# A change to a kernel

A Trainium2 kernel in Tile. Each change is traced through the code before it is run; then its result is given, and at the end why.

## The inputs

From the reference program:

~~~python
D_MODEL = 1024
BATCH = 1
SEQ = 256
DEPTH = 2
CHUNK = 64
Q_BLOCK = 128
EPS = 1e-6
GLA_HEADS = 4
GLA_DK = 64
GLA_DV = 128
GLA_RANK = 16
GLA_TAU = 16.0
DSA_HEADS = 4
DSA_HD = 128
IDX_HEADS = 8
IDX_HD = 64
TOPK_MAX = 256
DIFF_HEADS = 4
DIFF_HD = 64
BR_W = 512
N_BRANCH = 3
SIZES = [
    GLA_HEADS * GLA_DK, GLA_HEADS * GLA_DK, GLA_HEADS * GLA_DV, GLA_RANK, BR_W,
    DSA_HEADS * DSA_HD, DSA_HEADS * DSA_HD, DSA_HEADS * DSA_HD,
    IDX_HEADS * IDX_HD, IDX_HD, IDX_HEADS, BR_W,
    DIFF_HEADS * 2 * DIFF_HD, DIFF_HEADS * 2 * DIFF_HD, DIFF_HEADS * 2 * DIFF_HD, BR_W,
    N_BRANCH * D_MODEL,
]
N_IN = int(sum(SIZES))
SPLIT_AT = [int(s) for s in np.cumsum(SIZES)[:-1]]
kernel_name = "hybrid_gla_dsa_diff_chunk_causal"
F32 = jnp.float32
_drawn_inputs = setup_inputs
def setup_inputs(seed: int = 0) -> dict:
    key = jax.random.key(seed)
    ks = jax.random.split(key, 16)
    nrm = jax.random.normal
    L = DEPTH
    return {
        "x": nrm(ks[0], (BATCH, SEQ, D_MODEL), F32),
        "norm_g": 1.0 + 0.02 * nrm(ks[1], (L, D_MODEL), F32),
        "w_in": nrm(ks[2], (L, D_MODEL, N_IN), F32) * D_MODEL ** -0.5,
        "gla_wa2": nrm(ks[3], (L, GLA_RANK, GLA_HEADS * GLA_DK), F32) * GLA_RANK ** -0.5,
        "gla_ba": 1.0 + 0.1 * nrm(ks[4], (L, GLA_HEADS * GLA_DK), F32),
        "gla_norm_g": 1.0 + 0.02 * nrm(ks[5], (L, GLA_DV), F32),
        "dsa_qn_g": 1.0 + 0.02 * nrm(ks[6], (L, DSA_HD), F32),
        "dsa_kn_g": 1.0 + 0.02 * nrm(ks[7], (L, DSA_HD), F32),
        "diff_qn_g": 1.0 + 0.02 * nrm(ks[8], (L, DIFF_HD), F32),
        "diff_kn_g": 1.0 + 0.02 * nrm(ks[9], (L, DIFF_HD), F32),
        "diff_lq1": 0.1 * nrm(ks[10], (L, DIFF_HD), F32),
        "diff_lk1": 0.1 * nrm(ks[11], (L, DIFF_HD), F32),
        "diff_lq2": 0.1 * nrm(ks[12], (L, DIFF_HD), F32),
        "diff_lk2": 0.1 * nrm(ks[13], (L, DIFF_HD), F32),
        "w_br": nrm(ks[14], (L, N_BRANCH, BR_W, D_MODEL), F32) * BR_W ** -0.5,
        "w_out": nrm(ks[15], (L, D_MODEL, D_MODEL), F32) * D_MODEL ** -0.5,
    }
def setup_inputs(seed=0):
    import zlib
    import numpy as np
    out = dict(_drawn_inputs(seed))
    spreads = {}
    factors = {'gla_norm_g': 5.429,
     'dsa_qn_g': 8.0,
     'dsa_kn_g': 8.0,
     'diff_qn_g': 6.161,
     'diff_kn_g': 6.248,
     'diff_lq1': 3.288,
     'diff_lk1': 4.727,
     'diff_lq2': 8.0,
     'diff_lk2': 8.0}
    for name, (base, spread) in spreads.items():
        noise = np.random.default_rng([zlib.crc32(name.encode()), seed]).standard_normal(out[name].shape)
        drawn = base * np.exp(spread * noise) if base else spread * noise
        out[name] = __import__('jax').numpy.asarray(drawn.astype(out[name].dtype))
    for name, factor in factors.items():
        out[name] = (out[name] * factor).astype(out[name].dtype)
    return out
~~~

## The kernel

This version passes the check below. Parts that the changes do not touch are left out, as marked.

~~~python
import math
from contextlib import ExitStack
import concourse.bass as bass
import concourse.tile as tile
from concourse import mybir
from concourse._compat import with_exitstack
F32 = mybir.dt.float32
F32R = mybir.dt.float32r
BF16 = mybir.dt.bfloat16
AF = mybir.ActivationFunctionType
OP = mybir.AluOpType
AX = mybir.AxisListType.X
PSUM = bass.MemoryType.PSUM
L, T, D, BR = 2, 256, 1024, 512
P = 128
NOSYNC = mybir.DependencyInfo(mybir.DependencyClass.NoSync, mybir.DependencyReason.DATA)
CH = 512
KD8 = D // P
EPS = 1e-6
SMALL = 104
TOPK = 64
HALVES = ((slice(0, 64), slice(64, 128)), (slice(64, 128), slice(0, 64)))
NEG = -1e30
MASKED = -3.0e38
TAKEN = -3.4028234e38
COL = dict(gq=0, gk=256, gv=512, ga=1024, gz=1040, bq=1552, bk=2064, bv=2576, iq=3088, ik=3600,
           iw=3664, bz=3672, cq=4184, ck=4696, cv=5208, cz=5720, gate=6232)
PAIRS = {"A": ("gate2", "gate3"), "B": ("gate5", "gate1")}
ORDER = ["bq", "cq", "ck", "gate4", "cz", "bk", "cv", "gq", "iq", "B1", "gv", "B5", "bv", "B2", "B6", "gz", "B4",
         "A1", "A5", "B3", "bz", "gate0", "B7", "A2", "A6", "p20", "p00", "A4", "p21", "A3", "A7", "p10", "p01",
         "p11", "out00", "out10", "out01", "out11"]
NAMES = [n for c in ORDER if c[0] not in PAIRS for n in (c,)] + [n for c in PAIRS.values() for n in c]
def units_of(c):
    return 2 if c[0] == "p" or c.startswith("out") else 4
UNIT, NUNIT = {}, 0
for _c in NAMES:
    UNIT[_c] = NUNIT
    NUNIT += units_of(_c)
PLAN, USE = [], {}
BLOCKS = {"1": (0, 0), "2": (0, 2), "3": (1, 2)}
SUMS = {"5": "t1", "6": "t2", "4": "t4", "7": "t3"}
def plan():
    for c in ORDER:
        if c[0] not in PAIRS:
            entries = [("unit", UNIT[c] + i) for i in range(units_of(c))]
        elif c[1] in BLOCKS:
            n, a = BLOCKS[c[1]]
            entries = [("unit", UNIT[PAIRS[c[0]][n]] + a + i) for i in range(2)]
        else:
            entries = [(SUMS[c[1]], c[0], i) for i in range(2)]
        USE[c] = list(range(len(PLAN), len(PLAN) + len(entries)))
        PLAN.extend(entries)
plan()
NPLAN = len(PLAN)
SUMS_AHEAD, SUMS_ADD = {"t1": 12, "t3": 12}, 4
POOL_LO = []
def columns(*widths):
    at, res = 0, {}
    for name, w in widths:
        res[name] = (at, at + w)
        at += w
    return res, at
PK, NPK = columns(("ind", 2), ("qg", L), ("kg", L), ("dqg", L), ("dkg", L), ("glag", L * P))
PT, NPT = columns(("m0", P), ("m1", P), ("lam", L * 4 * 64))
HOLD = 3
MERGE_WAIT = 0
WARM = 14
AHEAD1 = (0, 2)
Y = dict(sm0=0, qk0=1, qk=3, dsa0=6, dec0=7, diff0=0, gla0=0, att0=6, top=1,
         blog=12, bpT=11, by=14, clog=4, cpT=2, cy=2, za=17, q2=5, st=30, go=9, sums=0)
BUFS = dict(w2=8, kp=28, w4=8, ev=2, raw=4, wt=5, ahead=21)
@with_exitstack
def trunk(ctx: ExitStack, tc: tile.TileContext, x0, x1, units, wsmall, pack, ptmp, wa2b, out):
    nc = tc.nc
    V, A, G = nc.vector, nc.scalar, nc.gpsimd
    class Tensor:
        chained, last = False, None
        def put(self, i):
            if not self.chained:
                self.last = i
            elif self.last is not None:
                tc.add_manual_dep(i.ins, self.last.ins.name, NOSYNC, reason="order")
            return i
        def matmul(self, *a, **k):
            return self.put(nc.tensor.matmul(*a, **k))
        def transpose(self, *a, **k):
            return self.put(nc.tensor.transpose(*a, **k))
    TE = Tensor()
    cp = ctx.enter_context(tc.tile_pool(name="cp", bufs=1))
    wp = ctx.enter_context(tc.tile_pool(name="wp", bufs=1))
    sp = ctx.enter_context(tc.tile_pool(name="sp", bufs=1))
    pp = ctx.enter_context(tc.tile_pool(name="pp", bufs=4, space=PSUM))
    cnt = [0]
    def nm(s):
        cnt[0] += 1
        return f"{s}_{cnt[0]}"
    def w2(shape, dt=F32, n="w2"):
        return sp.tile(shape, dt, tag="w2", bufs=BUFS["w2"], name=nm(n))
    def ev(shape, dt=F32, n="ev"):
        return sp.tile(shape, dt, tag="ev", bufs=BUFS["ev"], name=nm(n))
    def kp(shape, dt=F32, n="kp"):
        return sp.tile(shape, dt, tag="kp", bufs=BUFS["kp"], name=nm(n))
    def w4(shape, dt=F32, n="w4"):
        return sp.tile(shape, dt, tag="w4", bufs=BUFS["w4"], name=nm(n))
    def tiny(w, n="t"):
        return sp.tile([P, w], F32, tag="tiny", bufs=24, name=nm(n))
    def pj(shape, n="pj"):
        return pp.tile(shape, F32, tag="pj", bufs=4, name=nm(n))
    def at(shape, n="at"):
        return pp.tile(shape, F32, tag="at", bufs=4, name=nm(n))
    half = cp.tile([P, 16], F32, name="half")
    warm = cp.tile([P, 16], F32, name="warm")
    hTh = cp.tile([P, KD8, T], F32R, name="hTh")
    hTl = cp.tile([P, KD8, T], F32R, name="hTl")
    xe = cp.tile([P, D + P + L * KD8], F32, name="xe")
    xs = (xe[:, :D], cp.tile([P, D], F32, name="x"))
    HV = [slice(h * 512, h * 512 + 512) for h in range(2)]
    ident, gT = xe[:, D:D + P], xe[:, D + P:]
    pk = cp.tile([P, NPK], F32, name="pk")
    wah = cp.tile([P, L, 256], F32R, name="wah")
    wal = cp.tile([P, L, 256], F32R, name="wal")
    def pkc(name, a=0, b=None):
        s, e = PK[name]
        return pk[:, s + a:(e if b is None else s + b)]
    def ptc(pt, name, a=0, b=None):
        s, e = PT[name]
        return pt[:, s + a:(e if b is None else s + b)]
    class Stream:
        def __init__(self):
            self.raws, self.made, self.splits, self.after, self.sums = [], [], {}, {}, {}
        def hold(self, j, evac):
            if j in self.splits:
                for a, b in zip(self.splits[j], evac):
                    if b is not None:
                        tc.add_manual_dep(a.ins, b.ins.name, NOSYNC, reason="order")
            else:
                self.after[j] = evac
        def load(self):
            j = len(self.raws)
            l, (what, *arg) = j // NPLAN, PLAN[j % NPLAN]
            if what != "unit":
                self.raws.append(self.sums[l, "t3" if what == "t3" else "t1", *arg])
                return
            raw = wp.tile([P, 1024], F32, tag="raw", bufs=BUFS["raw"], name=nm("raw"))
            self.loaded = nc.sync.dma_start(raw, units[l * NUNIT + arg[0]])
            self.raws.append(raw)
        def add(self, l, what, pair, i):
            one, two = PAIRS[pair]
            u = l * NUNIT + (UNIT[two] + 2 if what in ("t2", "t3") else UNIT[one] + (2 if what == "t4" else 0))
            G.dma_start(self.sums[l, "t3" if what == "t3" else "t1", pair, i], units[u + i], accum_op=OP.add)
        def begin_sums(self, j):
            for what, ahead in SUMS_AHEAD.items():
                for n, adds in ((j + ahead, False), (j + ahead - SUMS_ADD, True)):
                    if n >= L * NPLAN or PLAN[n % NPLAN][0] != what:
                        continue
                    l, (_, pair, i) = n // NPLAN, PLAN[n % NPLAN]
                    if adds:
                        self.add(l, what, pair, i)
                    else:
                        t = self.sums[l, what, pair, i] = w4([P, 1024], F32, "sum")
                        order(nc.sync.dma_start(t, units[l * NUNIT + UNIT[PAIRS[pair][1]] + i]), self.loaded)
        def tiles(self):
            hi = wp.tile([P, 1024], F32R, tag="whi", bufs=BUFS["wt"], name=nm("whi"))
            lo = wp.tile([P, 1024], F32R, tag="wlo", bufs=BUFS["wt"], name=nm("wlo"))
            self.made.append((hi.rearrange("p (k n) -> p k n", k=2), lo.rearrange("p (k n) -> p k n", k=2)))
            return hi, lo
        def split(self):
            j = len(self.made)
            self.begin_sums(j)
            raw, (hi, lo) = self.raws[j], self.tiles()
            what, *arg = PLAN[j % NPLAN]
            a = A.activation(hi, raw, AF.Copy)
            if j % NPLAN in POOL_LO:
                self.splits[j] = (a,)
                for h in HV:
                    G.tensor_sub(lo[:, h], raw[:, h], hi[:, h].bitcast(F32))
            else:
                self.splits[j] = (a, V.tensor_sub(lo, raw, hi.bitcast(F32)))
            if what in ("t1", "t2"):
                self.add(j // NPLAN, "t2" if what == "t1" else "t4", *arg)
            if j in self.after:
                self.hold(j, self.after[j])
        def need(self, i, ahead=None):
            ahead = BUFS["ahead"] if ahead is None else ahead
            while len(self.made) < min(L * NPLAN, i + 1 + ahead):
                if len(self.raws) == len(self.made):
                    self.load()
                self.split()
            return self.made[i]
    ws = Stream()
    class Flow:
        def __init__(self):
            self.tasks, self.done = [], set()
        def start(self, gen, wait, need=()):
            self.tasks.append([wait, set(need), gen])
        def pump(self):
            for task in list(self.tasks):
                if not task[1] <= self.done:
                    continue
                if task[0] > 0:
                    task[0] -= 1
                    continue
                TE.chained = True
                try:
                    task[0] = next(task[2]) - 1
                except StopIteration:
                    self.tasks.remove(task)
                TE.chained = False
        def until(self, marks):
            while not marks <= self.done:
                self.pump()
    flow = Flow()
    def mm3(ps, lh, ll, rh, rl, first, last):
        TE.matmul(ps, lh, rh, start=first, stop=False)
        TE.matmul(ps, lh, rl, start=False, stop=False)
        TE.matmul(ps, ll, rh, start=False, stop=last)
    def rstd(ss, n, dim):
        v, r = tiny(n, "v"), tiny(n, "r")
        G.tensor_scalar(v, ss, 1.0 / dim, EPS, op0=OP.mult, op1=OP.add)
        G.tensor_tensor(r, v, half[:, :n], op=OP.pow)
        return r
    def split(ps, shape, n, mk=None):
        mk = mk or w2
        hi, lo = mk(shape, F32R, n + "h"), mk(shape, F32R, n + "l")
        A.activation(hi, ps, AF.Copy)
        V.tensor_sub(lo, ps, hi.bitcast(F32))
        return hi, lo
    ss = [cp.tile([P, 2], F32, name=f"ss{t}") for t in range(2)]
    def order(a, b):
        tc.add_manual_dep(a.ins, b.ins.name, NOSYNC, reason="order")
    def sumsq_v(t, hf):
        junk = w2([P, 512], F32, "junk")
        xh = xs[t][:, HV[hf]]
        return V.tensor_tensor_reduce(junk, xh, xh, scale=1.0 / D, scalar=0.0, op0=OP.mult, op1=OP.add,
                               accum_out=ss[t][:, hf:hf + 1])
    def sumsq(t, hf):
        junk = w2([P, 512], BF16, "junk")
        return A.activation(junk, xs[t][:, HV[hf]], AF.Square, scale=1.0 / math.sqrt(D), accum_out=ss[t][:, hf:hf + 1])
    def norm_scale(t):
        v, r = tiny(1, "v"), tiny(1, "r")
        a = V.scalar_tensor_tensor(v, ss[t][:, 0:1], EPS, ss[t][:, 1:2], op0=OP.add, op1=OP.add)
        return r, a, G.tensor_tensor(r, v, half[:, :1], op=OP.pow)
    def norm_half(t, hf, r, on_act=False):
        ps = [at([P, 2, P], "hps") for _ in range(2)]
        h = w2([P, 512], F32, "h")
        x = xs[t][:, HV[hf]]
        a = A.activation(h, x, AF.Copy, scale=r) if on_act else V.tensor_scalar_mul(h, x, r)
        for j in range(4):
            TE.transpose(ps[j % 2][:, j // 2], h[:, j * P:(j + 1) * P], ident)
        return ps, a
    def evac(l, t, k, ps):
        tt = slice(t * P, t * P + P)
        g = gT[:, l * KD8 + k:l * KD8 + k + 1]
        src = ps[k // 4][k % 2][:, k % 4 // 2]
        return (A.activation(hTh[:, k, tt], src, AF.Copy, scale=g),
                V.scalar_tensor_tensor(hTl[:, k, tt], src, g, hTh[:, k, tt].bitcast(F32),
                                       op0=OP.mult, op1=OP.subtract))
    def norm_in(l, t):
        r, v, _ = norm_scale(t)
        if t == 0:
            ws.hold(l * NPLAN + 1, (None, v))
        ps = [norm_half(t, hf, r, t in (0,))[0] for hf in range(2)]
        for k in range(KD8):
            e = evac(l, t, k, ps)
        if t == 0:
            ws.hold(l * NPLAN + HOLD, e)
        return e
    def project(jobs):
        for ps, lhs, u, r, nk, ts in jobs:
            for i in r:
                wh, wl = ws.need(u[i])
                for kk in range(2):
                    k = 2 * i + kk
                    for t in ts:
                        mm3(ps[t], *lhs(k, t), wh[:, kk], wl[:, kk], k == 0, k == nk - 1)
                    flow.pump()
    def hT(k, t):
        return hTh[:, k, t * P:(t + 1) * P], hTl[:, k, t * P:(t + 1) * P]
    def accs(c):
        return [pj([P, CH], c) for _ in range(2)]
    def use(l, key):
        return [l * NPLAN + i for i in USE[key]]
    def proj(c, u, lhs=hT):
        ps = accs(c)
        project([(ps, lhs, u, range(len(u)), 2 * len(u), (0, 1))])
        return ps
    def proj_first(l):
        p0, p1 = accs(ORDER[0]), accs(ORDER[1])
        u0, u1 = use(l, ORDER[0]), use(l, ORDER[1])
        n = AHEAD1[l > 0]
        project([(p0, hT, u0, range(4), KD8, (0,)), (p1, hT, u1, range(n), KD8, (0,)),
                 (p0, hT, u0, range(4), KD8, (1,))])
        yield p0
        project([(p1, hT, u1, range(n), KD8, (1,)), (p1, hT, u1, range(n, 4), KD8, (0, 1))])
        yield p1
    def headnorm(ps, nh, dh):
        sq = ev([P, CH], F32, "sq")
        A.activation(sq, ps, AF.Square)
        ss = tiny(nh, "ss")
        V.tensor_reduce(ss, sq.rearrange("p (h d) -> p h d", h=nh), axis=AX, op=OP.add)
        r = rstd(ss, nh, dh)
        n = ev([P, CH], F32, "qn")
        V.tensor_tensor(n.rearrange("p (h d) -> p h d", h=nh), ps.rearrange("p (h d) -> p h d", h=nh),
                        r.unsqueeze(2).to_broadcast([P, nh, dh]), op=OP.mult)
        return n
    def transposed(n):
        ps = at([P, 4, P], "qkT")
        for b in range(4):
            TE.transpose(ps[:, b], n[:, b * P:(b + 1) * P], ident)
        return ps
    def qkT(n, gain, hi, lo):
        ps = transposed(n)
        A.activation(hi, ps, AF.Copy, scale=gain)
        V.scalar_tensor_tensor(lo, ps, gain, hi.bitcast(F32), op0=OP.mult, op1=OP.subtract)
    def silu2(ps, n):
        th = ev([P, CH], F32, "th")
        A.activation(th, ps, AF.Tanh, scale=0.5)
        o = kp([P, CH], F32, n)
        V.scalar_tensor_tensor(o, th, 1.0, ps, op0=OP.add, op1=OP.mult)
        return o
    def yT(y):
        ps = at([P, 4, P], "yT")
        for b in range(4):
            TE.transpose(ps[:, b], y[:, b * P:(b + 1) * P], ident)
        return [[a[:, k] for k in range(4)] for a in split(ps, [P, 4, P], "yT", kp)]
    m01 = cp.tile([P, 2, P], F32R, name="m01")
    gains = cp.tile([P, 2 * L], F32, name="gains")
    nlam = cp.tile([P, L], F32, name="nlam")
    def constants():
        nc.sync.dma_start(pk, pack)
        pt = w4([P, NPT], F32, "pt")
        nc.sync.dma_start(pt, ptmp)
        wa = w2([P, L, 256], F32, "wa")
        nc.sync.dma_start(wa, wa2b)
        A.activation(wah, wa, AF.Copy)
        V.tensor_sub(wal, wa, wah.bitcast(F32))
        A.activation(m01[:, 0], ptc(pt, "m0"), AF.Copy)
        A.activation(m01[:, 1], ptc(pt, "m1"), AF.Copy)
        V.tensor_scalar_mul(gains[:, :L], pkc("qg"), 1.0 / math.sqrt(128.0))
        V.tensor_scalar_mul(gains[:, L:], pkc("dqg"), 0.125)
        for l in range(L):
            li = 0.8 - 0.6 * math.exp(-0.3 * l)
            e = tiny(2, "lame")
            for i in range(2):
                pr = sp.tile([P, 64], F32, tag="lamp", bufs=2, name=nm("lamp"))
# ... lines 346 to 352 left out
            V.tensor_scalar_add(nlam[:, l:l + 1], d, -li)
    idle = w2([P, CH], BF16, "idle")
    V.memset(idle, 0.0)
    ps = pj([P, CH], "idle")
    for _ in range(WARM):
        TE.matmul(ps, idle[:, :P], idle, start=True, stop=True)
    G.memset(half, -0.5)
    A.activation(warm, half, AF.Tanh)
    nc.sync.dma_start(xe, x0)
    for _ in range(3):
        ws.load()
    nc.sync.dma_start(xs[1], x1)
    ws.load()
    last = {}
    def chain(e, ins):
        if e in last:
            order(ins, last[e])
        last[e] = ins
    wt = [ws.tiles() for _ in range(4)]
    def hi(j, h, e):
        c, dst, src = slice(512 * h, 512 * h + 512), wt[j][0], ws.raws[j]
        chain(e, A.activation(dst[:, c], src[:, c], AF.Copy) if e == "A" else G.tensor_copy(dst[:, c], src[:, c]))
    def lo(j, h, e):
        c, (a, b) = slice(512 * h, 512 * h + 512), wt[j]
        chain(e, (V if e == "V" else G).tensor_sub(b[:, c], ws.raws[j][:, c], a[:, c].bitcast(F32)))
    def scale(t):
        r, a, b = norm_scale(t)
        chain("V", a)
        chain("G", b)
        return r
    def scaled(t, r):
        res = []
        for hf in range(2):
            ps, a = norm_half(t, hf, r)
            chain("V", a)
            res.append(ps)
        return res
    def evacs(t, ps, *ks):
        for k in ks:
            a, b = evac(0, t, k, ps)
            chain("A", a)
            chain("V", b)
    chain("A", sumsq(0, 0))
    chain("V", sumsq_v(0, 1))
    hi(0, 0, "A")
    hi(0, 1, "A")
    hps = scaled(0, scale(0))
    lo(0, 0, "V")
    evacs(0, hps, 0, 1)
    lo(0, 1, "V")
    evacs(0, hps, 2, 3)
    hi(1, 0, "A")
    lo(1, 0, "V")
    hi(1, 1, "A")
    evacs(0, hps, 4)
    lo(1, 1, "V")
    evacs(0, hps, 5)
    hi(2, 0, "A")
    lo(2, 0, "V")
    hi(2, 1, "A")
    lo(2, 1, "V")
    chain("A", sumsq(1, 0))
    evacs(0, hps, 6, 7)
    chain("V", sumsq_v(1, 1))
    hi(3, 0, "A")
    r = scale(1)
    lo(3, 0, "V")
    hi(3, 1, "A")
    hps = scaled(1, r)
    lo(3, 1, "V")
    evacs(1, hps, *range(KD8))
    ws.hold(4, (last["A"], last["V"]))
    merged = []
    for l in range(L):
        li = 0.8 - 0.6 * math.exp(-0.3 * l)
        yTs = {}
        small = []
        bqT = [(kp([P, 4, P], F32R, "bqh"), kp([P, 4, P], F32R, "bql")) for _ in range(2)]
        bkT = (w4([P, 4, T], F32R, "bkh"), w4([P, 4, T], F32R, "bkl"))
        tts = [slice(t * P, t * P + P) for t in range(2)]
        def cq_task(mark, ps, dst):
            n = headnorm(ps, 8, 64)
            yield Y["qk"]
            ps, gain = transposed(n), gains[:, L + l:L + l + 1]
            for c, (own, other) in enumerate(HALVES):
                A.activation(dst[c][own], ps[own], AF.Copy, scale=gain[own])
            for c, (own, other) in enumerate(HALVES):
                V.scalar_tensor_tensor(dst[c][other], ps[own], gain[own], dst[c][own].bitcast(F32),
                                       op0=OP.mult, op1=OP.subtract)
            flow.done.add(mark)
        def ck_task(mark, ps, tt):
            n = headnorm(ps, 8, 64)
            yield Y["qk"]
            ps, gain = transposed(n), pkc("dkg", l, l + 1)
            for c, (own, other) in enumerate(HALVES):
                A.activation(ckT[c][own, :, tt], ps[own], AF.Copy, scale=gain[own])
                V.scalar_tensor_tensor(ckT[2 + c][own, :, tt], ps[own], gain[own], ckT[c][own, :, tt].bitcast(F32),
                                       op0=OP.mult, op1=OP.subtract)
                A.activation(ckT[c][other, :, tt], ps[own], AF.Copy, scale=gain[own])
            flow.done.add(mark)
        def qk_task(mark, ps, nh, dh, gain, hi, lo):
            n = headnorm(ps, nh, dh)
            yield Y["qk"]
            qkT(n, gain, hi, lo)
            flow.done.add(mark)
        smT = (sp.tile([P, T], F32R, tag="smh", bufs=1, name=nm("smh")),
               sp.tile([P, T], F32R, tag="sml", bufs=1, name=nm("sml")))
        ikT = (sp.tile([P, T], F32R, tag="ikh", bufs=1, name=nm("ikh")),
               sp.tile([P, T], F32R, tag="ikl", bufs=1, name=nm("ikl")))
        iws = sp.tile([P, 2, 8], F32, tag="iws", bufs=4, name=nm("iws"))
        def load_small():
            wsr = w4([P, KD8 * SMALL], F32, "wsr")
            nc.sync.dma_start(wsr, wsmall[l])
            for h in range(2):
                r = wsr[:, h * 4 * SMALL:(h + 1) * 4 * SMALL]
                hi, lo = (kp([P, 4 * SMALL], F32R, n) for n in ("wsh", "wsl"))
                A.activation(hi, r, AF.Copy)
                V.tensor_sub(lo, r, hi.bitcast(F32))
                small.extend([a[:, k * SMALL:(k + 1) * SMALL] for a in (hi, lo)] for k in range(4))
        def small_task():
            G.memset(smT[0][96:P].bitcast(F32), 1.0)
            G.memset(smT[1][96:P].bitcast(F32), 0.0)
            ps = at([SMALL, T], "small")
            for k in range(KD8):
                mm3(ps, *small[k], hTh[:, k], hTl[:, k], k == 0, k == KD8 - 1)
            sm = w2([P, T], F32, "sm")
            A.activation(sm[:SMALL], ps, AF.Copy)
            A.activation(ikT[0][0:64], ps[0:64], AF.Copy)
            A.activation(ikT[0][64:P], ps[0:64], AF.Copy)
            V.tensor_sub(ikT[1][0:64], ps[0:64], ikT[0][0:64].bitcast(F32))
            A.activation(ikT[1][64:P], ikT[1][0:64].bitcast(F32), AF.Copy)
            A.activation(smT[0][:SMALL], ps, AF.Copy)
            V.tensor_sub(smT[1][:SMALL], ps, smT[0][:SMALL].bitcast(F32))
            yield 3
            tp = at([P, 2, SMALL], "iw")
            for t in range(2):
                TE.transpose(tp[:, t], sm[:SMALL, tts[t]], ident[:SMALL, :SMALL])
            V.tensor_scalar_mul(iws, tp[:, :, 96:104], 0.125 / math.sqrt(8.0))
            flow.done.add("iw")
        def project_T(c):
            for bp in range(2):
                ps = pj([P, 2, T], c)
                for j in range(2):
                    cb = slice((2 * bp + j) * P, (2 * bp + j + 1) * P)
                    for k in range(KD8):
                        wh, wl = ws.need(use(l, c)[k // 2])
                        mm3(ps[:, j], wh[:, k % 2, cb], wl[:, k % 2, cb], hTh[:, k], hTl[:, k], k == 0, k == KD8 - 1)
                        if k % 4 == 3:
                            flow.pump()
                yield ps
        def split_iq(ps):
            even, odd = w2([P, 2, T], F32R, "iqe"), w2([P, 2, T], F32R, "iqo")
            A.activation(even[0:64], ps[0:64], AF.Copy)
            A.activation(odd[64:P], ps[64:P], AF.Copy)
            V.tensor_sub(even[64:P], ps[0:64], even[0:64].bitcast(F32))
            V.tensor_sub(odd[0:64], ps[64:P], odd[64:P].bitcast(F32))
            return even, odd
        def dsa_index(t):
            S = (t + 1) * P
            acc = sp.tile([P, T], F32, tag="acc", bufs=2, name=nm("acc"))
# ... lines 513 to 534 left out
            work = sp.tile([P, T], F32, tag="work", bufs=2, name=nm("work"))
# ... lines 536 to 542 left out
            ns = sp.tile([P, T], BF16, tag="ns", bufs=2, name=nm("ns"))
            nf = sp.tile([P, T], BF16, tag="nf", bufs=1, name=nm("nf"))
# ... lines 545 to 549 left out
        def softmax_rows(ps, j, S, p, negm, sums, i):
            A.activation(p, ps[:, j], AF.Exp, bias=negm[:, i:i + 1], accum_out=sums[:, i:i + 1])
        def av(pT, vs, t):
            o = at([P, 4, P], "av")
            for h in range(4):
                hs = slice(h * P, h * P + P)
                for s in range(t + 1):
                    mm3(o[:, h], *pT[h][s], vs[s][0][:, hs], vs[s][1][:, hs], s == 0, s == t)
            return o
        def transposed_probs(pt, h0, per, t, pT):
            ps = at([P, per, t + 1, P], "pT")
            for j in range(per):
                for s in range(t + 1):
                    TE.transpose(ps[:, j, s], pt[:, j, s * P:(s + 1) * P], ident)
            hi, lo = split(ps, [P, per, t + 1, P], "pT")
            for j in range(per):
                pT[h0 + j] = [(hi[:, j, s], lo[:, j, s]) for s in range(t + 1)]
        def dsa_attend(t):
            S = (t + 1) * P
# ... lines 569 to 621 left out
        def dsa_task():
            flow.start(dsa_out(), Y["by"], {"bp0", "bp1", "bv", "bz"})
            yield from dsa_index(0)
            flow.start(dsa_attend(0), Y["att0"], {"bq0", "bk0"})
            yield from dsa_index(1)
            flow.start(dsa_attend(1), Y["att0"], {"bq1", "bk0", "bk1"})
        def diff_task(t):
            S = (t + 1) * P
# ... lines 630 to 662 left out
            yield Y["cpT"]
            o = av(pT, val["cv"], t)
            ss = tiny(4, "ss")
            junk = w2([P, CH], F32, "junk")
            for h in range(4):
                A.activation(junk[:, h * P:(h + 1) * P], o[:, h], AF.Square, scale=c1[:, h:h + 1],
                             accum_out=ss[:, h:h + 1])
            r = rstd(ss, 4, 128)
            f = tiny(4, "f")
            V.scalar_tensor_tensor(f, r, 0.5 * (1.0 - li), c1, op0=OP.mult, op1=OP.mult)
            y = w2([P, CH], F32, "yc")
            for h in range(4):
                hs = slice(h * P, h * P + P)
                V.scalar_tensor_tensor(y[:, hs], o[:, h], f[:, h:h + 1], val["cz"][t][:, hs], op0=OP.mult, op1=OP.mult)
            yield Y["cy"]
            yTs[2, t] = yT(y)
# ... lines 679 to 681 left out
        def decay_task():
            za = at([P, 2, 256], "za")
            for t in range(2):
                mm3(za[:, t], smT[0][:, tts[t]], smT[1][:, tts[t]], wah[:, l], wal[:, l], True, True)
            ab = w2([P, 2, 256], F32, "ab")
            A.activation(ab, za, AF.Abs)
            A.activation(ab, ab, AF.Exp, scale=-1.0)
            A.activation(ab, ab, AF.Ln, bias=1.0)
            la = w2([P, 2, 256], F32, "la")
            V.scalar_tensor_tensor(la, za, 0.0, ab, op0=OP.min, op1=OP.subtract)
            lah, lal = split(la, [P, 2, 256], "la")
            yield Y["za"]
            dec = at([P, 4], "dec")
            for h in range(4):
                for c in range(2):
                    TE.matmul(dec[c * 64:c * 64 + 64, h:h + 1], la[:, 1, h * 64:h * 64 + 64],
                              pkc("ind", c, c + 1), start=True, stop=True)
            A.activation(decay, dec, AF.Exp, scale=1.0 / 16.0)
            for t in range(2):
                Dp = at([P, 2, 256], "D")
                for c in range(2):
                    TE.matmul(Dp[:, c], m01[:, c], lah[:, t], start=True, stop=False)
                    TE.matmul(Dp[:, c], m01[:, c], lal[:, t], start=False, stop=True)
                E = kp([P, 2, 256], F32, "E")
                G.memset(E[64:P, 0], 0.0)
                A.activation(E[0:64, 0], Dp[0:64, 0], AF.Exp, scale=1.0 / 16.0)
                A.activation(E[:, 1], Dp[:, 1], AF.Exp, scale=1.0 / 16.0)
                Es.append(E)
                yield 1
            flow.done.add("dec")
        def gqk_task(ps_):
            q2s = []
            for t, ps in enumerate(ps_):
                q2 = kp([P, 4, 2, 64], F32, "q2")
                G.memset(q2[0:64, :, 1], 0.0)
                G.memset(q2[64:P, :, 0], 0.0)
                A.activation(q2[0:64, :, 0], ps[0:64, 0:256].rearrange("p (h d) -> p h d", h=4), AF.Copy)
                A.activation(q2[64:P, :, 1], ps[64:P, 0:256].rearrange("p (h d) -> p h d", h=4), AF.Copy)
                kf = w2([P, 4, 2, 64], F32, "kf")
                for c in range(2):
                    V.tensor_mul(kf[:, :, c], ps[:, 256:512].rearrange("p (h d) -> p h d", h=4),
                                 Es[t][:, c].rearrange("p (h d) -> p h d", h=4))
                kd.append(split(kf, [P, 4, 2, 64], "kd", kp))
                q2s.append(q2)
            yield Y["q2"]
            for t in range(2):
                qps = at([P, 4, P], "q2T")
                for h in range(4):
                    TE.transpose(qps[:, h], q2s[t][:, h].rearrange("p c d -> p (c d)"), ident)
                q2T.append(split(qps, [P, 4, P], "q2T", kp))
                yield 1
            flow.done.add("gq")
        def gla_task():
            carry = None
            S, o = [], []
            for t in range(2):
                sps = at([P, 4, P], "state")
                for h in range(4):
                    lh = kd[t][0][:, h].rearrange("p c d -> p (c d)")
                    ll = kd[t][1][:, h].rearrange("p c d -> p (c d)")
                    hs = slice(h * P, h * P + P)
                    mm3(sps[:, h], lh, ll, val["gv"][t][0][:, hs], val["gv"][t][1][:, hs], True, True)
                if t == 0:
                    carry = w2([P, 4, P], F32, "carry")
                    A.activation(carry[0:64], sps[64:P], AF.Copy)
                    A.activation(carry[64:P], sps[64:P], AF.Copy)
                    S.append(split(sps, [P, 4, P], "S"))
                else:
                    sd = w2([P, 4, P], F32, "sd")
                    V.tensor_tensor(sd, carry, decay.unsqueeze(2).to_broadcast([P, 4, P]), op=OP.mult)
                    V.tensor_tensor(sd, sps, sd, op=OP.add)
                    S.append(split(sd, [P, 4, P], "S"))
                yield 1
            ys = []
            for t in range(2):
                yield 1
                o = at([P, 4, P], "go")
                for h in range(4):
                    mm3(o[:, h], q2T[t][0][:, h], q2T[t][1][:, h], S[t][0][:, h], S[t][1][:, h], True, True)
                ss = tiny(4, "ss")
                junk = w2([P, CH], F32, "junk")
                for h in range(4):
                    A.activation(junk[:, h * P:(h + 1) * P], o[:, h], AF.Square, scale=0.125, accum_out=ss[:, h:h + 1])
                r = rstd(ss, 4, 128)
                f = tiny(4, "f")
                V.tensor_scalar_mul(f, r, 0.125 * 0.5)
                y = w2([P, CH], F32, "ya")
                for h in range(4):
                    hs = slice(h * P, h * P + P)
                    V.scalar_tensor_tensor(y[:, hs], o[:, h], f[:, h:h + 1], val["gz"][t][:, hs], op0=OP.mult, op1=OP.mult)
                ys.append(y)
            for t in range(2):
                yield Y["go"]
                yTs[0, t] = yT(ys[t])
                flow.done.add(f"y0{t}")
        notsel, val, th, mT = {}, {}, {}, {}
        bpT = [[w4([P, 4, T], F32R, "bpT") for _ in range(2)], [w2([P, 4, P], F32R, "bpT") for _ in range(2)]]
        flow.done.clear()
        cqT = [[kp([P, 4, P], F32R, "cq") for _ in range(2)] for _ in range(2)]
        ckT = [w4([P, 4, T], F32R, "ck") for _ in range(4)]
        for c, (own, other) in enumerate(HALVES):
            G.memset(ckT[2 + c][other].bitcast(F32), 0.0)
        heads = {
# ... lines 785 to 787 left out
        def merge_task(n, m):
            for t in range(2):
                ps = at([P, 4, P], "mT")
                for k in range(4):
                    TE.transpose(ps[:, k], m[t][:, k * P:(k + 1) * P], ident)
                hi, lo = kp([P, 4, P], F32R, "mTh"), kp([P, 4, P], F32R, "mTl")
                merged[:] = (A.activation(hi, ps, AF.Copy, scale=0.5),
                             V.scalar_tensor_tensor(lo, ps, 0.5, hi.bitcast(F32), op0=OP.mult, op1=OP.subtract))
                mT[n, t] = (hi, lo)
                yield 1
        def branch(c):
            b, n = int(c[1]), int(c[2])
            flow.until({f"y{b}{t}" for t in range(2)})
            pb = proj(c, use(l, c), lambda k, t: (yTs[b, t][0][k], yTs[b, t][1][k]))
            if n not in ms:
                ms[n] = [kp([P, CH], F32, "m") for _ in range(2)]
            for t, m in enumerate(ms[n]):
                g = th.pop((2 * b + n, t))
                if b == 2:
                    V.scalar_tensor_tensor(m, g, 1.0, pb[t], op0=OP.add, op1=OP.mult)
                else:
                    V.scalar_tensor_tensor(g, g, 1.0, pb[t], op0=OP.add, op1=OP.mult)
                    V.tensor_add(m, m, g)
# ... lines 811 to 813 left out
        def rows(a):
            return a.rearrange("p (k n) -> p k n", k=4)
        def block(i, j):
            return [a[:, 4 * j:4 * j + 4, tts[i]] for a in (hTh, hTl)]
        S4 = []
        def sums_task():
            f32 = [[a.bitcast(F32) for a in block(i, j)] for i, j in ((0, 0), (0, 1), (1, 0), (1, 1))]
            a11, a12, a21, a22 = f32
            def made(f):
                S4.append(split(f, [P, 4, P], "s",
                                lambda shape, dt, n: sp.tile(shape, dt, tag="s4", bufs=8, name=nm(n))))
            def difference(a, b):
                f, e = w2([P, 4, P], F32, "sf"), w2([P, 4, P], F32, "se")
                V.tensor_sub(f, a[0], b[0])
                V.tensor_sub(e, a[1], b[1])
                V.tensor_add(f, f, e)
                return f
# ... lines 831 to 841 left out
        class Pair:
            def __init__(self, name):
                self.name, self.c = name, {}
            def tile(self, i, j):
                self.c[i, j] = th[int(PAIRS[self.name][j][4]), i] = kp([P, CH], F32, "gate")
                return self.c[i, j]
            def product(self, q):
                lhs = dict(zip("1234567", (block(0, 0), block(0, 1), S4[2], block(1, 1), S4[0], S4[1], S4[3])))[q]
                ps = pj([P, CH], "q" + q)
                for i, u in enumerate(use(l, self.name + q)):
                    wh, wl = ws.need(u)
                    for kk in range(2):
                        k = 2 * i + kk
                        mm3(ps, lhs[0][:, k], lhs[1][:, k], wh[:, kk], wl[:, kk], k == 0, k == 3)
                    flow.pump()
                return ps
            def step(self, q):
                if q == "1":
                    for i, j in ((0, 1), (0, 0), (1, 1), (1, 0)):
                        self.tile(i, j)
                c11, c12, c21, c22 = (self.c[i, j] for i in range(2) for j in range(2))
                done, ps = (), self.product(q)
                if q == "1":
                    A.activation(c12, ps, AF.Copy)
                elif q == "2":
                    V.tensor_add(c11, ps, c12)
                    done = (c11,)
                elif q == "5":
                    A.activation(c22, ps, AF.Copy)
                elif q == "6":
                    V.tensor_add(c12, ps, c12)
# ... lines 873 to 875 left out
                elif q == "3":
                    V.tensor_add(c12, ps, c22)
                    done = (c12,)
                else:
                    V.tensor_add(c21, ps, c21)
                    V.tensor_sub(c22, c22, ps)
                    done = (c21, c22)
                for c in done:
                    A.activation(c, c, AF.Tanh, scale=0.5)
        flow.start(dsa_task(), Y["dsa0"], {"iq", "iw"})
        flow.start(decay_task(), Y["dec0"], {"iw"})
        for t in range(2):
            flow.start(diff_task(t), Y["diff0"], {"cq0", "cq1", "ck0", "ck1", "cv", "cz"})
        flow.start(gla_task(), Y["gla0"], {"gq", "gv", "gz"})
        flow.start(sums_task(), Y["sums"], {"bk0"})
        firsts = proj_first(l)
        pairs = {}
        for c in ORDER:
            if c[0] in PAIRS:
                if c[0] not in pairs:
                    pairs[c[0]] = Pair(c[0])
                pairs[c[0]].step(c[1])
# ... lines 898 to 903 left out
            if c == "bz":
                val["bz"] = [silu2(ps.rearrange("p j t -> p (j t)"), "bz") for ps in project_T("bz")]
                flow.done.add("bz")
                continue
            if c == "iq":
                iqT = [split_iq(ps) for ps in project_T(c)]
                flow.done.add(c)
                continue
            ps_ = next(firsts) if c in ORDER[:2] else proj(c, use(l, c))
            if c == "bq":
                with ExitStack() as behind:
                    for i in (last[e] for e in "AV") if l == 0 else merged:
                        behind.enter_context(tc.issue_after(i.ins))
                    load_small()
                    if l == 0:
                        constants()
                flow.start(small_task(), Y["sm0"])
            if c in heads:
                nh, dh, gain, dst = heads[c]
                for t in range(2):
                    flow.start(qk_task(f"{c}{t}", ps_[t], nh, dh, gain, *dst[t]), Y["qk0"])
            elif c == "cq":
                for t in range(2):
                    flow.start(cq_task(f"{c}{t}", ps_[t], cqT[t]), Y["qk0"])
            elif c == "ck":
                for t in range(2):
                    flow.start(ck_task(f"{c}{t}", ps_[t], tts[t]), Y["qk0"])
            elif c == "gq":
                flow.start(gqk_task(ps_), 0, {"dec"})
            elif c.startswith("gate"):
                for t in range(2):
                    th[int(c[4]), t] = kp([P, CH], F32, "gate")
                    A.activation(th[int(c[4]), t], ps_[t], AF.Tanh, scale=0.5)
            elif c[1] == "v":
                val[c] = [split(ps, [P, CH], c, kp) for ps in ps_]
                flow.done.add(c)
            else:
                val[c] = [silu2(ps, c) for ps in ps_]
                if c == "gz":
                    for g in val[c]:
                        g3 = g.rearrange("p (h d) -> p h d", h=4)
                        G.tensor_tensor(g3, g3, pkc("glag", l * P, l * P + P).unsqueeze(1).to_broadcast([P, 4, P]),
                                        op=OP.mult)
                flow.done.add(c)
        po = {(n, t): pj([P, CH], "out") for n in range(2) for t in range(2)}
        po_end = at([P, 256], "out") if l + 1 == L else None
        for h, n, t in ((0, 0, 0), (0, 0, 1), (0, 1, 0), (0, 1, 1), (1, 0, 0), (1, 1, 0), (1, 0, 1), (1, 1, 1)):
            cols = [(po[n, t], slice(0, CH))]
            if (l, n, t) == (L - 1, 1, 1):
                cols = [(po[n, t][:, :256], slice(0, 256)), (po_end, slice(256, CH))]
            for ps, c in cols:
                for k in range(4):
                    wh, wl = ws.need(use(l, f"out{n}{h}")[k // 2])
                    hi, lo = mT[h, t]
                    mm3(ps, hi[:, k], lo[:, k], wh[:, k % 2, c], wl[:, k % 2, c],
                        h == 0 and k == 0, h == 1 and k == 3)
                    if k % 2:
                        flow.pump()
                if h == 0:
                    continue
                xc = xs[t][:, n * CH + c.start:n * CH + c.stop]
                V.tensor_add(xc, ps, xc)
                if l + 1 == L:
                    nc.sync.dma_start(out[t * P:(t + 1) * P, n * CH + c.start:n * CH + c.stop], xc)
                else:
                    square = (sumsq_v if (t, n) == (0, 1) else sumsq)(t, n)
                    if (t, n) == (1, 1):
                        order(square, behind[0])
                    if n == 1:
                        behind = norm_in(l + 1, t)
def _lay_out(inputs):
# ... lines 975 to 978 left out
    def unit(w):
        n, m = w.shape
        return w.reshape(2, P, m).transpose(1, 0, 2).reshape(P, 2 * m)
    units = np.empty((L * NUNIT, P, 1024), f)
    small = np.empty((L, P, KD8 * SMALL), f)
    i = 0
    for l in range(L):
        for name in NAMES:
            n = int(name[-1]) if name[-1].isdigit() else 0
            if name[0] == "p":
                b = int(name[1])
                parts = [w_br[l, b, h * 256:h * 256 + 256, n * CH:n * CH + CH] for h in range(2)]
            elif name.startswith("out"):
                n, h0 = int(name[3]), 512 * int(name[4])
                parts = [w_out[l, h0 + h * 256:h0 + h * 256 + 256, n * CH:n * CH + CH] for h in range(2)]
            else:
                c = COL["gate"] + CH * n if name.startswith("gate") else COL[name]
                parts = [w_in[l, h * 256:h * 256 + 256, c:c + CH] for h in range(4)]
            for p in parts:
# ... lines 998 to 1003 left out
    def put(name, a):
        dst, (s, e) = (pack, PK[name]) if name in PK else (ptmp, PT[name])
        dst[:, s:e] = a
    r = np.arange(P)
# ... lines 1008 to 1024 left out
def kernel(**inputs):
# ... lines 1026 to 1030 left out
    for name, a in _lay_out(inputs).items():
        a = np.ascontiguousarray(a)
        arrays[f"in_{name}"] = a
        args.append(nc.dram_tensor(f"in_{name}", a.shape, mybir.dt.from_np(a.dtype), kind="ExternalInput").ap())
    out = nc.dram_tensor("out", (T, D), F32, kind="ExternalOutput").ap()
# ... lines 1036 to 1040 left out
~~~

## The check

Each version is built for the chip and then run in the instruction-level simulator with its race detector on. The run must end, and the outputs must be finite and agree with the reference within bounds. A version can fail by a data race, a semaphore race, a deadlock, NaN or inf, wrong values, a read of memory that it has not written, or a refusal by the build. The simulator fills memory that was never written with NaN and refuses most reads of bytes that still belong to an earlier tile. Tile gives a tile its slot at its first write; tiles of one tag take their slots in the order in which the code first writes them, while other ready work may be reordered; a deadlock over slots is found when the kernel is built. The race detector takes semaphore waits and drains, with what follows from them, as order. Queue order serves between TensorE's matmuls and transposes, except in the row-tile case below; on another engine it does not order a compute instruction's write after an earlier compute instruction's read, whatever the distance. It also counts as data races, when nothing orders them, two engines on one PSUM bank and 32-partition quadrant, reads included; two matmuls from different row tiles of one tiling mode into one bank and quadrant; and two Pool instructions in which different Q7 cores both read or both write the same 16 partitions, the cores being counted from each operand's start partition. A wait on an engine's compute instruction covers its earlier compute instructions. Most reads of SBUF or PSUM bytes last written under another tensor's name are refused, padding included.

## Change 1, to the kernel above

~~~diff
--- before.py
+++ after.py
@@ -53,7 +53,7 @@
 plan()
 NPLAN = len(PLAN)
 SUMS_AHEAD, SUMS_ADD = {"t1": 12, "t3": 12}, 4
-POOL_LO = []
+POOL_LO = [USE[c][i] for c, i in []]
 def columns(*widths):
     at, res = 0, {}
     for name, w in widths:
@@ -68,7 +68,7 @@
 AHEAD1 = (0, 2)
 Y = dict(sm0=0, qk0=1, qk=3, dsa0=6, dec0=7, diff0=0, gla0=0, att0=6, top=1,
          blog=12, bpT=11, by=14, clog=4, cpT=2, cy=2, za=17, q2=5, st=30, go=9, sums=0)
-BUFS = dict(w2=8, kp=28, w4=8, ev=2, raw=4, wt=5, ahead=21)
+BUFS = dict(w2=8, kp=24, w4=8, ev=2, raw=4, wt=5, ahead=21, pair=2)
 @with_exitstack
 def trunk(ctx: ExitStack, tc: tile.TileContext, x0, x1, units, wsmall, pack, ptmp, wa2b, out):
     nc = tc.nc
@@ -214,6 +214,22 @@
         TE.matmul(ps, lh, rh, start=first, stop=False)
         TE.matmul(ps, lh, rl, start=False, stop=False)
         TE.matmul(ps, ll, rh, start=False, stop=last)
+    def mm2(ps, lh, ll, r, first, last):
+        if not last or first:
+            TE.matmul(ps, lh, r, start=first, stop=False)
+        TE.matmul(ps[:, 0], ll, r[:, 0], start=False, stop=first and last)
+        if last and not first:
+            TE.matmul(ps, lh, r, start=False, stop=True)
+    def both(ps, o):
+        for i, p in enumerate(ps):
+            A.activation(o[:, 2 * i:2 * i + 2], p[:, :, 1], AF.Copy)
+            V.tensor_tensor(o[:, 2 * i:2 * i + 2], p[:, :, 0], o[:, 2 * i:2 * i + 2], op=OP.add)
+        return o
+    def split2(ps, shape, n):
+        t = sp.tile([P, 2] + shape, F32R, tag="pair", bufs=BUFS["pair"], name=nm(n))
+        A.activation(t[:, 0], ps, AF.Copy)
+        V.tensor_sub(t[:, 1], ps, t[:, 0].bitcast(F32))
+        return t
     def rstd(ss, n, dim):
         v, r = tiny(n, "v"), tiny(n, "r")
         G.tensor_scalar(v, ss, 1.0 / dim, EPS, op0=OP.mult, op1=OP.add)
@@ -735,12 +751,12 @@
             carry = None
             S, o = [], []
             for t in range(2):
-                sps = at([P, 4, P], "state")
+                ps = [at([P, 2, 2, P], "state") for _ in range(2)]
                 for h in range(4):
                     lh = kd[t][0][:, h].rearrange("p c d -> p (c d)")
                     ll = kd[t][1][:, h].rearrange("p c d -> p (c d)")
-                    hs = slice(h * P, h * P + P)
-                    mm3(sps[:, h], lh, ll, val["gv"][t][0][:, hs], val["gv"][t][1][:, hs], True, True)
+                    mm2(ps[h // 2][:, h % 2], lh, ll, val["gv"][t][:, :, h * P:h * P + P], True, True)
+                sps = both(ps, w2([P, 4, P], F32, "state"))
                 if t == 0:
                     carry = w2([P, 4, P], F32, "carry")
                     A.activation(carry[0:64], sps[64:P], AF.Copy)
@@ -935,7 +951,7 @@
                     th[int(c[4]), t] = kp([P, CH], F32, "gate")
                     A.activation(th[int(c[4]), t], ps_[t], AF.Tanh, scale=0.5)
             elif c[1] == "v":
-                val[c] = [split(ps, [P, CH], c, kp) for ps in ps_]
+                val[c] = [split2(ps, [CH], c) if c in ('gv',) else split(ps, [P, CH], c, kp) for ps in ps_]
                 flow.done.add(c)
             else:
                 val[c] = [silu2(ps, c) for ps in ps_]
~~~

### Trace

1. The hunks in diff order.
 - `POOL_LO = [USE[c][i] for c, i in []]`: a module constant.
 - `BUFS`: tag `kp` goes from 28 to 24 slots, and a new tag `pair` has 2.
 - New helpers: `mm2` (two matmuls per group), `both` (PSUM to a `w2` tile), `split2` (a `pair` tile `[P, 2, 512]` F32R).
 - `gla_task`: the state product uses two `at` tiles `[P, 2, 2, P]` instead of one `[P, 4, P]`, and `sps` becomes a `w2` tile in SBUF.
 - The `v` arm: `gv` is made by `split2`; `bv` and `cv` keep `split(..., kp)`.

2. `POOL_LO`. The comprehension runs over an empty list, so it is `[]` as before. `j % NPLAN in POOL_LO` stays false. Closed.

3. Space. Each `kp` slot is 512 x 4 = 2048 bytes, since its tiles are `[P, 512]`, `[P, 4, P]`, `[P, 2, 256]` or smaller. Four slots fewer give back 8192 bytes. A `pair` tile is 2 x 512 x 4 = 4096 bytes, two of them 8192. The net is zero.

4. `split2`. `A.activation(t[:, 0], ps, AF.Copy)` writes 512 columns of a `[P, 2, 512]` tile from a `[P, 512]` accumulator. `V.tensor_sub(t[:, 1], ps, t[:, 0].bitcast(F32))` writes the rest, with one PSUM input and one SBUF input, which keeps the Trainium skill's PSUM page limit of one PSUM tensor input. Both halves are written before any matmul reads them, under the tile's own name. Two tiles per layer fill both slots. Layer 1's first `gv` waits for layer 0's state matmuls, which precede it in the code and need nothing from layer 1.

5. `mm2` for h=0: the output is `ps[0][:, 0]`, shape `[P, 2, 128]`, columns 0..255. The moving operand `val["gv"][t][:, :, 0:128]` is `[P, 2, 128]`, 256 columns. With `first` and `last` both True, the first matmul has `start=True` and puts lh·hi in columns 0..127 and lh·lo in 128..255. The second, `TE.matmul(ps[:, 0], ll, r[:, 0], start=False, stop=True)`, adds ll·hi to columns 0..127. The third is skipped by `last and not first`. All three products of `mm3` are present.

6. Does the `start` of h=1 damage h=0? Both lie in one 2 KiB bank, and the PSUM page says `first_mm` clears bits over the whole bank, not data. h=0's last accumulate is issued before h=1's start, and TensorE matmuls complete in program order. h=1 starts over columns 256..511 and then adds to 256..383, whose bits its own first matmul set. h=2 and h=3 repeat this in the second tile. The earlier sums stay readable.

7. `both`. For i=0, ACT copies `p[:, :, 1]` (`[P, 2, 128]`) to `o[:, 0:2]`; then V adds `p[:, :, 0]` and that SBUF half. V reads what ACT wrote, so Tile orders it, and the two do not read the bank together. For i=1, ACT may read `ps[1]` while V reads `ps[0]`: each tile is exactly 2048 bytes, so the banks differ. Heads 2i and 2i+1 go to `o[:, 2i:2i+2]`, as `S[t][0][:, h]` expects.

8. Consumers of `sps` in SBUF. The carry copies read `sps[64:P]` on ACT with one input. `split(sps, ...)` subtracts two SBUF tiles that both start at partition 0. For t=1, `V.tensor_tensor(sd, sps, sd)` also has both inputs starting at partition 0, so the two-quadrant hang of the VectorE page does not arise. All 512 columns were written by `both`. `val["gv"]` has no other printed reader.

9. `at` slots. Each state step takes two of four. Their release needs `both`, which needs only a `w2` slot. The two tiles of t=1 can follow once those of t=0 are read. No cycle is visible.

10. `w2` slots (8). For t=0: state, carry, Sh, Sl; the state is free after `Sl`. For t=1: carry and two S tiles are live, plus state and sd: five. After the add, carry and state go; the S pair of t=1 again makes five (two S, sd, two S). `bpT[1]` can hold two more until `dsa_out`: seven of eight. The bodies of `dsa_index`, `dsa_attend` and `diff_task` are partly left out, so their temporaries cannot be counted. Of the new tiles, the state is released by consumers in the same step.

11. `kp` at 24: can a later peak, when `gv` no longer holds slots, need more? A tile blocks only if its release needs a `kp` tile that comes later. Around `gz`: gate4 2, the yT of branch 2 4, kd 4, q2T 4, B tiles, bv 4, gz 2, perhaps bqT 4. The sum can pass 24, but kd is released by the state matmuls, which now read `pair` and write `at`, no `kp`. Before, four gv tiles stood in the same sum, so the reduction by four matches here.

12. The late peak, just before `p20`. Held until the branches: gate4 2, gate0 2, B tiles 4, yT of the three branches 12. Of A, ORDER has run A1, A5, A2, A6, which print first writes of c12, c22 and c11: 3. The printed arms of these four show no write of c21; lines 873 to 875 are left out (the arm of "4" must be there, and A4 follows p00). The total is 23. bv and bz leave through `dsa_out` (left out), which need not write later `kp` tiles on what is printed.

13. `p20`: `V.scalar_tensor_tensor(m, g, 1.0, pb[t], ...)` writes m[0] while gate4[0] is live: 24, exactly full. gate4[0] is then free, so m[1] makes 24 again, and after it 23. p00 updates in place and frees gate0: 21. A4 adds c21: 22. p21's matmuls then free branch 2's four yT tiles. The merge's mT tiles follow at lower counts. At the end of the layer the eight mT tiles leave through the output matmuls, which need no `kp`. The peak fits with nothing to spare, on the condition that c21 of A is first written at A4.

14. If `yT1[0]` from `dsa_out` is coded while bv and bz are still live, the code-order count reaches 26. Is that a cycle? The slot is only awaited; work of the other t that frees bv and bz is independent of it and can be scheduled meanwhile. The printed lines do not show a cycle.

15. Weighing. Arithmetic, bank use and operands of the new state product are sound, closed by the `start` flags of `mm2` and the bank-sized tiles. The riskiest element is `kp=24`; its late peak is 24 of 24, closed by gate4 leaving as m is written. The remaining risk is a slot deadlock through unseen lines. The forecast is a pass.

Verdict before the run: it passes the check (chance of passing: 77 in 100).

### Result

The version deadlocked.

~~~text
DeadlockException: Deadlock detected!
Tile gate_551_2253 (needed by I-2726, InstTensorTensor from kernel.py::883) is waiting for a slot of tag 'kp' of pool 'sp' (bufs=24); all of that tag's slots are held by bvh_481_1978, bvh_483_1982, bvl_482_1979, bvl_484_1983, bz_608_2505, bz_614_2567, gate_231_863, gate_232_865, gate_409_1666, gate_410_1667, gate_411_1668, gate_412_1669, gate_550_2252, gate_552_2254, gate_633_2668, gate_634_2670, yTh_386_1532, yTh_402_1635, yTh_611_2537, yTh_631_2658, yTl_387_1533, yTl_403_1636, yTl_612_2538, yTl_632_2659.
Tile p00_666_2797 (needed by I-2805, InstMatmult from kernel.py::85) is waiting for a slot of tag 'pj' of pool 'pp' (bufs=4); all of that tag's slots are held by p20_656_2755, p20_657_2756, q2_642_2701, q6_649_2728.
Tile whi_597_2435 (needed by I-2437, InstActivation from kernel.py::172) is waiting for a slot of tag 'whi' of pool 'wp' (bufs=5); all of that tag's slots are held by whi_559_2272, whi_574_2331, whi_586_2390, whi_590_2408, whi_593_2420.
Tile raw_624_2623 (needed by I-2624, InstDMACopy from kernel.py::145) is waiting for a slot of tag 'raw' of pool 'wp' (bufs=4); all of that tag's slots are held by raw_596_2433, raw_599_2445, raw_602_2457, raw_620_2596.
If the tiles on a line above must be live at the same time, raise bufs= for their tag or give some of them another tag.
  line 1052, in kernel: with tile.TileContext(nc, schedule_with_timeline_sim=True) as tc:
~~~

## Trying a fix

The `kp` line lists 24 holders: four bv, two bz, gate4 (231, 232), B's four gates (409 to 412), gate0 (633, 634), eight yT, and A's c12 (550) and c22 (552). A2 needs a 25th for c11 (551). Step 12 left out the six bv and bz tiles. They leave through `dsa_out`, whose matmuls likely wait behind later products: q2, q6 and two p20 tiles fill `pj`, so p00 waits. The line that sets it off is `kp=24`. By this stage `gv` is read, so its two `pair` slots stand idle and the cut is no longer matched. The repair has to supply room without more SBUF, since step 3's total was kept. A's four gates fit exactly into those slots; they are first written after `gv` and leave before layer 1's `gv`.

~~~diff
--- before.py
+++ after.py
@@ -858,7 +858,13 @@
         class Pair:
             def __init__(self, name):
-                self.name, self.c = name, {}
+                self.name, self.c, self.wide = name, {}, {}
             def tile(self, i, j):
-                self.c[i, j] = th[int(PAIRS[self.name][j][4]), i] = kp([P, CH], F32, "gate")
+                if self.name == "A":
+                    if i not in self.wide:
+                        self.wide[i] = sp.tile([P, 2, CH], F32, tag="pair", bufs=BUFS["pair"], name=nm("gate"))
+                    g = self.wide[i][:, j]
+                else:
+                    g = kp([P, CH], F32, "gate")
+                self.c[i, j] = th[int(PAIRS[self.name][j][4]), i] = g
                 return self.c[i, j]
             def product(self, q):
~~~

At A2 `kp` then holds 22 tiles, and c11 needs none of them. If the first branch 1 yT pair comes before p20's m tiles and before bv leaves, bz[0] has gone: 23, and p20's m tiles reach 24 of 24. The `pair` total stays 8192 bytes. A1 and A5 wait only for the state matmuls, which need no gate of A. Each half is written whole before it is read. Left-out lines of `dsa_out` and the tight count are the remaining risk; a pass is likely. Chance of passing: 82 in 100.

The patched version passed the check.

The run confirms that A's gates fit the idle `pair` slots and that 24 `kp` slots suffice; it was not run on a chip. It does not show that the peak is exactly 24, nor test the guess about `dsa_out`. "bz[0] has gone" rests on left-out lines: `project_T` makes each bz tile for two column blocks of both t, and the printed code does not show when either one leaves. The change stays whole. What is given up is overlap: A's gates now wait for `gv`'s readers, and layer 1's `gv` for A's gates.

## Why change 1 failed

A rule that bears here, from the section on the check, is that tiles of one tag are first written in code order. From "bz" to the write of A2 there are 8 + 2 + 2 = 12 pumps, fewer than `by=14`, so the work of `dsa_out` is coded after c11. Its `kp` tiles cannot go first, and `put` chains its matmuls behind a main one. Which of the two keeps `bv` and `bz` held is decided in the left-out lines of `dsa_out`; the message shows only that they are held. Before the change, `kp=28` left room for c11.

On a chip. The build stops while the instructions are being ordered, so no program exists and nothing reaches a chip.

The trace in hindsight. Step 11 asked about a later peak without `gv`, but answered with the sum around `gz`. There "so the reduction by four matches here" holds, since `gla_task` also needs "gz" and `gv` is still live; it says nothing about a later peak. By A2 the branch 0 `yT` tiles, made by `gla_task` after its state matmuls, are in place, so `gv` no longer counts.

Step 12 then let `bv` and `bz` leave and counted twelve `yT` tiles, where A2 has eight. Counting pumps from "bz" against `by=14` in `ORDER` would have shown this. Step 13's fit of 24 rests on the same assumption, and step 15 repeats it as the late peak.

Step 14 did reach a count above 24, but dismissed it with "can be scheduled meanwhile". It did not test `TE.chained = True` in `pump`, which ties a task's matmuls to the preceding main matmul, itself dependent on `pj` slots. In the patched version A's four gates are out of `kp`, so that count no longer includes them.

To carry over. When a tag loses as many slots as the tiles moved out of it, recount the peak at each first write of that tag and check that the moved tiles were live there. Place each release in code order by counting task waits, and follow its chained matmuls to the other tags they need.
